# A change to a kernel

A Trainium2 kernel in Tile. Each change is traced through the code before it is run; then its result is given, and at the end why.

## The inputs

From the reference program:

~~~python
D_MODEL = 1024
BATCH = 1
SEQ = 128
DEPTH = 1
DEC_BATCH = 1
DEC_SEQ = 1024
PAST_LEN = 128
GRID_W = 64
CHUNK = 128
D_G = 1024
G_HEADS = 8
G_DIM = D_G // G_HEADS
D_RNN = 1024
LRU_HEADS = 16
LRU_DIM = D_RNN // LRU_HEADS
CONV_W = 4
CONV_PAD_L = 2
LRU_C = 8.0
D_FF = 4 * D_MODEL
N_MOD = 6
EPS = 1e-6
SPLITS = [D_G, 2 * D_G, 2 * D_G + D_RNN, 2 * D_G + 2 * D_RNN, 2 * D_G + 2 * D_RNN + D_MODEL]
IN_COLS = 2 * D_G + 2 * D_RNN + 2 * D_MODEL
kernel_name = "hybrid_gmlp_rglru_diffusion_step"
_drawn_inputs = setup_inputs
def setup_inputs(seed: int = 0) -> dict:
    key = jax.random.key(seed)
    ks = jax.random.split(key, 32)
    nrm = lambda k, s, sc: jax.random.normal(k, s, jnp.float32) * sc
    p_lam = jax.random.uniform(ks[20], (DEPTH, 2, D_RNN), jnp.float32, 0.9, 0.999)
    return {
        'x_prompt': nrm(ks[0], (BATCH, SEQ, D_MODEL), 1.0),
        'x_sample': nrm(ks[1], (DEC_BATCH, DEC_SEQ, D_MODEL), 1.0),
        'state_lru': nrm(ks[2], (DEC_BATCH, DEPTH, 2, D_RNN), 0.5),
        'c': nrm(ks[3], (DEC_BATCH, D_MODEL), 1.0),
        'c_ctx': nrm(ks[4], (D_MODEL,), 1.0),
        'w_ada': nrm(ks[5], (DEPTH, D_MODEL, N_MOD * D_MODEL), 0.5 * D_MODEL ** -0.5),
        'b_ada': nrm(ks[6], (DEPTH, N_MOD * D_MODEL), 0.01),
        'g_pre_mix': 1.0 + nrm(ks[7], (DEPTH, D_MODEL), 0.05),
        'g_post_mix': 1.0 + nrm(ks[8], (DEPTH, D_MODEL), 0.05),
        'g_pre_mlp': 1.0 + nrm(ks[9], (DEPTH, D_MODEL), 0.05),
        'g_post_mlp': 1.0 + nrm(ks[10], (DEPTH, D_MODEL), 0.05),
        'w_in': nrm(ks[11], (DEPTH, D_MODEL, IN_COLS), D_MODEL ** -0.5),
        'g_sgu': 1.0 + nrm(ks[12], (DEPTH, D_G), 0.05),
        'w_sp': nrm(ks[13], (DEPTH, G_HEADS, CHUNK, CHUNK), CHUNK ** -0.5),
        'b_sp': 1.0 + nrm(ks[14], (DEPTH, G_HEADS, CHUNK), 0.05),
        'conv_w': nrm(ks[15], (DEPTH, CONV_W, D_RNN), CONV_W ** -0.5),
        'conv_b': nrm(ks[16], (DEPTH, D_RNN), 0.01),
        'w_ra': nrm(ks[17], (DEPTH, 2, LRU_HEADS, LRU_DIM, LRU_DIM), LRU_DIM ** -0.5),
        'b_ra': nrm(ks[18], (DEPTH, 2, D_RNN), 0.1),
        'w_ri': nrm(ks[19], (DEPTH, 2, LRU_HEADS, LRU_DIM, LRU_DIM), LRU_DIM ** -0.5),
        'b_ri': nrm(ks[21], (DEPTH, 2, D_RNN), 0.1),
        'lam': jnp.log(p_lam) - jnp.log1p(-p_lam),
        'w_br_g': nrm(ks[22], (DEPTH, D_G, D_MODEL), D_G ** -0.5),
        'w_br_r': nrm(ks[23], (DEPTH, D_RNN, D_MODEL), D_RNN ** -0.5),
        'w_out': nrm(ks[24], (DEPTH, D_MODEL, D_MODEL), D_MODEL ** -0.5),
        'w_ff1': nrm(ks[25], (DEPTH, D_MODEL, D_FF), D_MODEL ** -0.5),
        'w_ff2': nrm(ks[26], (DEPTH, D_FF, D_MODEL), D_FF ** -0.5),
    }
def setup_inputs(seed=0):
    import zlib
    import numpy as np
    out = dict(_drawn_inputs(seed))
    spreads = {}
    factors = {'state_lru': 7.429,
     'g_post_mix': 4.33,
     'g_pre_mlp': 3.628,
     'g_post_mlp': 4.108,
     'g_sgu': 7.947,
     'b_sp': 8.0,
     'b_ra': 2.868}
    for name, (base, spread) in spreads.items():
        noise = np.random.default_rng([zlib.crc32(name.encode()), seed]).standard_normal(out[name].shape)
        drawn = base * np.exp(spread * noise) if base else spread * noise
        out[name] = __import__('jax').numpy.asarray(drawn.astype(out[name].dtype))
    for name, factor in factors.items():
        out[name] = (out[name] * factor).astype(out[name].dtype)
    return out
~~~

## The kernel

This version passes the check below. Parts that the changes do not touch are left out, as marked.

~~~python
from contextlib import ExitStack
import concourse.bass as bass
import concourse.tile as tile
from concourse import mybir
from concourse._compat import with_exitstack
from concourse.bass_isa import ReduceOp
F32 = mybir.dt.float32
F32R = mybir.dt.float32r
AF = mybir.ActivationFunctionType
ALU = mybir.AluOpType
PSUM = bass.MemoryType.PSUM
P = 128
D = 1024
KT = D // P
NS = 1024
NP = 128
NT = NS + NP
NTT = NT // P
CW = 384
NC3 = NT // CW
SLOTS = 48
V_CW, V_CB, V_BG, V_LAM, V_H0 = 0, 32, 40, 72, 88
V_GPM, V_GSG, V_C, V_GPL, V_BADA = 104, 112, 120, 136, 144
NV = 192
@with_exitstack
def tile_layer(ctx: ExitStack, tc: tile.TileContext, x, vec, rows, bsp, w_spT, ident_in, w_ada1, w_ada, w_in, w_gate,
               w_br_g, w_br_r, w_out, w_ff1, w_ff2, y_p, y_s, st_out):
    nc = tc.nc
    pe, act, dve, pool, sp = nc.tensor, nc.scalar, nc.vector, nc.gpsimd, nc.sync
    ctx.enter_context(tc.manual_schedule())
    cp = ctx.enter_context(tc.tile_pool(name="cp", bufs=1))
    up = ctx.enter_context(tc.tile_pool(name="up", bufs=SLOTS))
    cnt = [0]
    def U(name, dt=F32, shape=(P, NT)):
        cnt[0] += 1
        return up.tile(list(shape), dt, tag="u", name=f"{name}_{cnt[0]}")
    def C(name, shape, dt=F32):
        return cp.tile(list(shape), dt, tag=name, name=name)
    def f32(t):
        return t.bitcast(F32)
    def split(src, name, shape=(P, NT), eng=None):
        hi, lo = U(name + "h", F32R, shape), U(name + "l", F32R, shape)
        act.activation(hi, src, AF.Copy)
        (eng or dve).tensor_tensor(lo, src, f32(hi), op=ALU.subtract)
        return hi, lo
    def chunks(ap):
        return ap.rearrange("p (c n) -> p c n", c=NC3)
    d_mr = [tc.dram_tile([P, NT], F32, name=f"d_mr{j}") for j in range(KT)]
    d_yr = [tc.dram_tile([P, NT], F32, name=f"d_yr{j}") for j in range(KT - 1)]
    d_x1 = [tc.dram_tile([P, D], F32, name=f"d_xa{t}") for t in range(NTT)]
    d_mod = [[tc.dram_tile([1, D], F32, name=f"d_mod{m}{v}") for v in range(2)] for m in range(4)]
    V = C("V", [P, NV])
    ident = C("ident", [P, P])
    sp.dma_start(V, vec)
    sp.dma_start(ident, ident_in)
    expo = C("expo", [P, 16])
    pool.memset(expo, -0.5)
    sil = C("sil", [P, KT, 2])
    tmp16 = C("tmp16", [P, KT, 2])
    cv = V[:, V_C:V_C + 16].rearrange("p (v k) -> p k v", v=2)
    act.activation(tmp16, cv, AF.Tanh, scale=0.5)
    dve.scalar_tensor_tensor(sil, tmp16, 1.0, cv, op0=ALU.add, op1=ALU.mult)
    dve.tensor_scalar(sil, sil, 0.5, None, op0=ALU.mult)
    def rsqrt_mean(dst, ss, eps):
        pool.tensor_scalar(ss, ss, 1.0 / D, eps, op0=ALU.mult, op1=ALU.add)
        pool.tensor_tensor(dst, ss, expo[:, :dst.shape[-1]], op=ALU.pow)
    w_in_cols = {"u": 0, "xr": 16, "gr": 24, "ga": 32, "gb": 40}
    stream = []
    for j in range(KT):
        stream += [("xr", j), ("gr", j)]
    stream += [("gb", 0), ("gb", 1), ("gb", 2), ("gb", 3), ("gb", 4)]
    for j in range(KT):
        stream += [("br", j)] + ([("gb", j + 5)] if j + 5 < KT else [])
    stream += [("ga", j) for j in range(KT)]
    stream += [("u", j) for j in range(KT)]
    stream += [("bg", j) for j in range(KT)]
    stream += [("f1", j) for j in range(32)]
    def wsrc(kind, j):
        if kind in w_in_cols:
            return w_in[w_in_cols[kind] + j]
        return {"br": w_br_r, "bg": w_br_g, "f1": w_ff1}[kind][j]
    wraw, wconv, wopen = {}, {}, {}
    wpos = [0]
    def w_load(i):
        if i < len(stream) and i not in wraw:
            t = U("wr", F32, (P, D))
            sp.dma_start(t, wsrc(*stream[i]))
            wraw[i] = t
    def w_hi(i, eng=None):
        if i < len(stream) and i not in wconv:
            w_load(i)
            raw = wraw.pop(i)
            wraw[i] = None
            hi, lo = U("wh", F32R, (P, D)), U("wl", F32R, (P, D))
            if eng is None:
                act.activation(hi, raw, AF.Copy)
            else:
                eng.tensor_copy(hi, raw)
            wconv[i] = (hi, lo)
            wopen[i] = raw
    def w_lo(i, eng=None):
        if i in wopen:
            hi, lo = wconv[i]
            (eng or dve).tensor_tensor(lo, wopen.pop(i), f32(hi), op=ALU.subtract)
    def w_convert(i):
        w_hi(i)
        w_lo(i)
    def w_next(kind, j, ahead=True, load=True):
        i = wpos[0]
        assert stream[i] == (kind, j), (stream[i], kind, j)
        w_convert(i)
        wpos[0] += 1
        if load:
            w_load(i + 1)
            w_load(i + 2)
        if ahead:
            w_convert(i + 1)
        return wconv.pop(i)
    def kmm(ps, W, X, k, passes, cs=range(NC3)):
        for p in passes:
            w, v = ((W[0], 0), (W[0], 1), (W[1], 0))[p]
            for c in cs:
                pe.matmul(ps(c), w[:, k * P:(k + 1) * P], X[k][v](c), start=k == 0 and p == 0, stop=k == KT - 1 and p == 2)
    def colmm(ps, W, X, cs=range(NC3), ks=range(KT), between=None, at=()):
        n = 0
        for k in ks:
            for p in range(3):
                kmm(ps, W, X, k, (p,), cs)
                n += NC3
                if between is not None and n in at:
                    next(between)
    def acc(t):
        return lambda c: t[:, c * CW:(c + 1) * CW]
    A1B1 = C("A1B1", [P, 16, 2])
    B1, A1 = A1B1[:, 0:8, :], A1B1[:, 8:16, :]
    ss0, r0 = C("ss0", [P, 16]), C("r0", [P, 16])
    xT = [U("xT") for k in range(KT)]
    silp = U("silp", F32, (P, KT, P))
    pool.memset(silp, 0.0)
    dve.tensor_copy(silp[:, :, 0:2], sil)
    sils = U("sils", F32R, (P, KT, P))
# ... lines 142 to 145 left out
    for t in range(NTT):
        xt.append(U("x", F32, (P, D)))
        sp.dma_start(xt[t], x[t * P:(t + 1) * P, :])
    def ada1_load(g):
        for k in range(KT):
            wa[g, k] = U("wa", F32, (P, D))
            sp.dma_start(wa[g, k], w_ada1[g, k])
    ada1_load(0)
    def ada1_split(g, k, eng=None):
        return split(wa.pop((g, k)), "wa", (P, D), eng)
    def ada1_whole(k, pm):
        w = wa.pop((0, k))
        for q in range(2):
            pe.matmul(pm[q], silp[:, k, :], w[:, q * 512:(q + 1) * 512], start=k == 0, stop=False)
    def ada1(k, pm, w):
        for q in range(2):
            for i in range(2):
                pe.matmul(pm[q], sils[:, k, :], w[i][:, q * 512:(q + 1) * 512], start=k == 0 and i == 0,
                          stop=k == KT - 1 and i == 1)
    def ada1_rows(pm):
        mrow = U("mrow", F32, (4, 2, 512))
        dve.tensor_copy(mrow[:, 0, :], pm[0][:4, :])
        act.activation(mrow[:, 1, :], pm[1][:4, :], AF.Copy)
        return mrow
    def ada1_cols(g, mrow, pmt):
        for i in range(8):
            pe.transpose(pmt[:, i * 4:i * 4 + 4], mrow[:, i // 4, i % 4 * P:(i % 4 + 1) * P], ident[:4, :4])
        o = A1B1.rearrange("p (m g k) v -> p m g k v", m=2, g=2)[:, :, g]
        pt = pmt[:, :32].rearrange("p (m k w v) -> p m k w v", m=2, k=4, w=2)
        bias = V[:, V_BADA:V_BADA + 16].rearrange("p (m g k) -> p m g k", m=2, g=2)[:, :, g]
        dve.tensor_tensor(o, pt[:, :, :, 0], bias.unsqueeze(3).to_broadcast([P, 2, 4, 2]), op=ALU.add)
        dve.tensor_tensor(o, o, pt[:, :, :, 1], op=ALU.add)
        gain = V[:, V_GPM + g * 4:V_GPM + g * 4 + 4].unsqueeze(2).to_broadcast([P, 4, 2])
        dve.scalar_tensor_tensor(o[:, 1], o[:, 1], 1.0, gain, op0=ALU.add, op1=ALU.mult)
# ... lines 180 to 182 left out
    def small():
        lam = V[:, V_LAM:V_LAM + 16]
        act.activation(e1, lam, AF.Abs)
        act.activation(e1, e1, AF.Exp, scale=-1.0)
        dve.tensor_scalar(s1, e1, 2.0, None, op0=ALU.add)
        dve.reciprocal(s1, s1)
# ... lines 189 to 201 left out
    pq = pqs.enter_context(tc.tile_pool(name="pq", bufs=2, space=PSUM, reuse_waits="tile"))
    def P1(name):
        cnt[0] += 1
        return pq.tile([P, 512], F32, tag="p1", name=f"{name}_{cnt[0]}")
    pm1 = [P1("pm") for q in range(2)]
    def warm_up(n):
        for i in range(n):
            pe.matmul(pm1[0], sils[:, 0, :], sils[:, :4, :].rearrange("p k n -> p (k n)"), start=True, stop=True)
    with tc.tile_pool(name="p0", bufs=2, space=PSUM, reuse_waits="tile") as p0:
# ... lines 211 to 214 left out
        def x_norm(t):
            act.activation(junk[:, :D], xt[t], AF.Square, accum_out=ss0[:, t:t + 1])
            rsqrt_mean(r0[:, t:t + 1], ss0[:, t:t + 1], 1e-6)
        def x_scale(t):
            dve.tensor_scalar(xt[t], xt[t], r0[:, t:t + 1], None, op0=ALU.mult)
        pts = {}
        def x_transpose(c, ks):
            for k in ks:
                pts[c, k] = p0.tile([P, CW], F32, tag="pt", name=f"pt{c}_{k}", bufs=4)
                for t in range(3):
                    pe.transpose(pts[c, k][:, t * P:(t + 1) * P], xt[3 * c + t][:, k * P:(k + 1) * P], ident)
        def x_evict(c, ks):
            for k in ks:
                o, pt = xT[k][:, c * CW:(c + 1) * CW], pts.pop((c, k))
                if k % 3 == 1:
                    act.activation(o, pt, AF.Copy)
                else:
                    dve.tensor_copy(o, pt)
        pm = [p0.tile([P, 512], F32, tag="pm", name=f"pm{q}", bufs=2) for q in range(2)]
# ... lines 234 to 267 left out
        pmt = p0.tile([P, CW], F32, tag="pt", name="pmt", bufs=4)
        ada1_cols(0, mrow, pmt)
        warm_up(9)
    with tc.tile_pool(name="pa", bufs=2, space=PSUM, reuse_waits="tile") as pa:
        bank3 = [0]
        def P3(name):
            cnt[0] += 1
            bank3[0] ^= 1
            return pa.tile([P, NC3, 512], F32, tag=f"p3{bank3[0]}", name=f"{name}_{cnt[0]}", bufs=1)
        def pc(t):
            return lambda c: t[:, c, :CW]
        hT, X = [], []
        def modulate(k):
            h, hi, lo = xT[k], U("hh", F32R), U("hl", F32R)
            for v, s in ((0, slice(0, NS)), (1, slice(NS, NT))):
                A, B = A1[:, k, v:v + 1], B1[:, k, v:v + 1]
                for c in (slice(0, CW), slice(CW, NS)) if (k, v) == (0, 0) else (s,):
                    act.activation(hi[:, c], h[:, c], AF.Identity, scale=A, bias=B)
                dve.tensor_scalar(h[:, s], h[:, s], A, B, op0=ALU.mult, op1=ALU.add)
            dve.tensor_tensor(lo, h, f32(hi), op=ALU.subtract)
            xT[k] = None
            hT.append((hi, lo))
            X.append((acc(hi), acc(lo)))
        W0, W1 = w_next("xr", 0, ahead=False, load=False), w_next("gr", 0, ahead=False, load=False)
        px, pg = P3("xr"), P3("gr")
        def ada1_step(ks):
            for k in ks:
                ada1(k, pm1, ada1_split(1, k, pool if k % 2 else None))
        both = ((px, W0), (pg, W1))
        modulate(0)
        modulate(1)
        def k_both(k):
            for passes in ((0, 2), (1,)):
                for ps, W in both:
                    kmm(pc(ps), W, X, k, passes)
# ... lines 303 to 305 left out
        modulate(2)
        colmm(pc(px), W0, X, ks=(2,))
        ada1_step((4, 5))
        modulate(3)
# ... lines 310 to 315 left out
        modulate(4)
        colmm(pc(px), W0, X, ks=(3,))
        colmm(pc(pg), W1, X, ks=(3,))
        k_both(4)
        del mrow, silp, sils, pm
        for k in range(5, KT):
            modulate(k)
            colmm(pc(px), W0, X, ks=(k,))
            colmm(pc(pg), W1, X, ks=(k,))
        del W0, W1
        w_convert(2)
        def gate_hi(j):
            raw = U("gwr", F32, (P, 512))
            sp.dma_start(raw, w_gate[j])
            w = U("gw", F32R, (P, 1024))
            pool.tensor_copy(w[:, :512], raw)
            return raw, w
        def gate_lo(raw, w):
            dve.tensor_tensor(w[:, 512:], raw, f32(w[:, :512]), op=ALU.subtract)
            return w
        def col_matmul(kind, j, between=None, at=(), ahead=False):
            W = w_next(kind, j, ahead=ahead)
            ps = P3(kind)
            colmm(pc(ps), W, X, between=between, at=at)
            return ps
        def xr_evict(ps):
            xr = U("xr")
            act.activation(chunks(xr), ps[:, :, :CW], AF.Copy)
            return xr
        def conv(j, xr):
            xc = U("xc")
            w = lambda k: V[:, V_CW + k * 8 + j:V_CW + k * 8 + j + 1]
            dve.tensor_scalar(xc, xr, w(2), V[:, V_CB + j:V_CB + j + 1], op0=ALU.mult, op1=ALU.add)
            for s, e in ((0, NS), (NS, NT)):
                for k, d in ((0, -2), (1, -1), (3, 1)):
                    a, b = max(s, s - d), min(e, e - d)
                    dve.scalar_tensor_tensor(xc[:, a:b], xr[:, a + d:b + d], w(k), xc[:, a:b], op0=ALU.mult, op1=ALU.add)
            return xc
        def gates(j, gw, xs):
            th = []
            def steps():
                for d in range(2):
                    th.extend([U("th"), U("th")])
                    for h in range(2):
                        ps = P3("g")
                        bank3[0] ^= 1
                        i = d * 2 + h
                        for w in range(2):
                            for c in range(NC3):
                                pe.matmul(ps[:, c, :CW], gw[:, w * 512 + i * P:w * 512 + (i + 1) * P], acc(xs[h])(c),
                                          start=w == 0, stop=w == 1)
                        col = (d * KT + j) * 2 + h
                        o = slice(h * 64, h * 64 + 64)
                        for g in range(2):
                            q = slice(g * 64, g * 64 + 64)
                            act.activation(chunks(th[2 * d + (g ^ h)][o, :]), ps[q, :, :CW], AF.Tanh, scale=0.5,
                                           bias=hbg[q, col:col + 1])
                        yield
            return th, steps()
        def head_hi(xc, xs, h):
            o = slice(h * 64, h * 64 + 64)
            act.activation(xs[h][o, :], xc[o, :], AF.Copy)
        def head_lo(xc, xs):
            for h in range(2):
                o, r = slice(h * 64, h * 64 + 64), slice(64 - h * 64, 128 - h * 64)
                dve.tensor_tensor(xs[h][r, :], xc[o, :], f32(xs[h][o, :]), op=ALU.subtract)
        def decay_tanh(j, th, d):
            tp = U("tp")
            c = slice(d * 8 + j, d * 8 + j + 1)
            act.activation(tp, th[2 * d], AF.Tanh, scale=sp2[:, c], bias=sp2[:, c])
            return tp
        def decay_exp(j, th, d):
            c = slice(d * 8 + j, d * 8 + j + 1)
            act.activation(th[2 * d], th[2 * d], AF.Exp, scale=sp4n[:, c], bias=sp4n[:, c])
        def decay(th, tps):
            for d in range(2):
                a = th[2 * d]
                dve.scalar_tensor_tensor(a, a, 1.0, tps[d], op0=ALU.add, op1=ALU.mult)
                dve.tensor_scalar(a, a, -1.0, 1.0, op0=ALU.mult, op1=ALU.add)
        def norm_act(tps):
            ms = [U("m") for d in range(2)]
            for d in range(2):
                act.activation(ms[d], tps[d], AF.Sqrt, scale=0.25)
            return ms
        def scan(j, d, xc, th, m):
            a, thi = th[2 * d], th[2 * d + 1]
            dve.scalar_tensor_tensor(m, m, 2.5e-7, xc, op0=ALU.max, op1=ALU.mult)
            dve.scalar_tensor_tensor(m, thi, 1.0, m, op0=ALU.add, op1=ALU.mult)
            dve.scalar_tensor_tensor(m, a, 1.0, m, op0=ALU.add, op1=ALU.mult)
            for s, e in ((0, NS), (NS, NT)):
                init = V[:, V_H0 + d * 8 + j:V_H0 + d * 8 + j + 1] if s == 0 else 0.0
                o, aa, bb = thi[:, s:e], a[:, s:e], m[:, s:e]
                if d:
                    o, aa, bb = o[:, ::-1], aa[:, ::-1], bb[:, ::-1]
                dve.tensor_tensor_scan(o, aa, bb, init, op0=ALU.mult, op1=ALU.add)
            last = NS if d else NT - 1
            pool.tensor_copy(states[:, d * 8 + j:d * 8 + j + 1], thi[:, last:last + 1])
        def finish(j, th, eng):
            h = th[1]
            eng.tensor_tensor(h, h, th[3], op=ALU.add)
            y = U("yr")
            eng.tensor_tensor(y, h, gg.pop(j), op=ALU.mult)
            if j + 1 < KT:
                pool.dma_start(d_yr[j], y)
            else:
                yr[j] = y
        def gelu(ps):
            gg = U("gg")
            act.activation(chunks(gg), ps[:, :, :CW], AF.Gelu_apprx_tanh)
            return gg
        def gb_tanh(ps):
            t = U("tb")
            act.activation(chunks(t), ps[:, :, :CW], AF.Tanh, scale=0.5)
            return t
        yr, yrs = {}, []
        warm = C("warm", [P, 1])
        pool.memset(warm, 0.0)
        gg, xcs, tb = {}, {}, {}
        def yr_load(js):
            for j in js:
                yr[j] = U("yrl")
                sp.dma_start(yr[j], d_yr[j])
        def yr_split(js):
            for j in js:
                yrs.append(split(yr.pop(j), "yr"))
        raw, gw = gate_hi(0)
        w_hi(3)
        w_lo(3)
        small()
        gate_lo(raw, gw)
        xr = xr_evict(px)
        gg[0] = gelu(pg)
        del px, pg
        xc = conv(0, xr)
        xs = [U("xs", F32R), U("xs", F32R)]
        for h in range(2):
            head_hi(xc, xs, h)
        head_lo(xc, xs)
        pgr = prev = steps = late = None
        def inner(steps, j, th, tps, nxt):
            next(steps)
            if nxt:
                head_hi(*nxt, 0)
            yield
            next(steps)
            if nxt:
                head_hi(*nxt, 1)
            yield
            for s in steps:
                yield
        for j in range(KT + 1):
            more = j + 1 < KT
            kx, kg = ((("xr", j + 1), ("gr", j + 1)) if more else (("gb", 2 * (j + 1 - KT)), ("gb", 2 * (j + 1 - KT) + 1)))
            if pgr and j < KT:
                gg[j] = gelu(pgr)
            px = col_matmul(*kx, between=steps, at=(12, 30))
            if prev:
                xcp, thp, tps = prev
                for d in range(2):
                    tps.append(decay_tanh(j - 1, thp, d))
                for d in range(2):
                    decay_exp(j - 1, thp, d)
            if more:
                xr = xr_evict(px)
                xcn = conv(j + 1, xr)
                nxt = xcn, [U("xs", F32R), U("xs", F32R)]
            else:
                tb[kx[1]] = gb_tanh(px)
                nxt = None
            if prev:
                ms, tpp = norm_act(tps), tps
            act.activation(warm, warm, AF.Gelu_apprx_tanh)
            if j < KT:
                th, steps = gates(j, gw, xs)
                steps = inner(steps, j, th, [], nxt)
                del xs
            else:
                steps = None
            del px
            pgr = col_matmul(*kg, between=steps, at=(30, 54))
            i = wpos[0]
            w_hi(i, pool)
            w_lo(i)
            w_hi(i + 1, pool)
            if more:
                raw, gw = gate_hi(j + 1)
            if late:
                finish(*late)
                late = None
            if prev:
                decay(thp, tpp)
                scan(j - 1, 0, xcp, thp, ms[0])
                del tpp
            w_lo(i + 1)
            if more:
                gate_lo(raw, gw)
                del raw
                head_lo(*nxt)
            if prev:
                scan(j - 1, 1, xcp, thp, ms[1])
                late = j - 1, thp, pool if j < KT else dve
                del xcp, thp, ms
            if j == KT - 1:
                yr_load(range(3))
                tb[1] = gb_tanh(pgr)
                yr_split(range(3))
            if j < KT:
                prev = xc, th, []
                del th
            if more:
                xc, xs = nxt
            del nxt
        yr_load(range(3, KT - 1))
        tb[3] = gb_tanh(pgr)
        finish(*late)
        del xc, prev, pgr, xr, gw, xcn, steps, late, tps
        yr_split(range(3, KT - 1))
        tb[4] = gb_tanh(col_matmul("gb", 4))
        yr_split((KT - 1,))
        pst = P1("pst")
        pe.transpose(pst[:16, :P], states, ident)
        sto = C("sto", [16, P])
        act.activation(sto, pst[:16, :P], AF.Copy)
        sp.dma_start(st_out, sto)
        rowt = {}
        def ada_load(m, k):
            raw = U("wa", F32, (P, D))
            sp.dma_start(raw, w_ada[k * P:(k + 1) * P, (2 + m) * D:(3 + m) * D])
            return raw
        ada_ready = {}
        ada_sums, ada_rows = [], []
        def ada_row():
            for m, v, t in ada_rows:
                sp.dma_start(d_mod[m][v], t[0:1, :])
            ada_rows.clear()
            if ada_sums:
                m, v, t = ada_sums.pop(0)
                o = U("adr", F32, (P, D))
                pool.partition_all_reduce(o, t, P, ReduceOp.add)
                ada_rows.append((m, v, o))
        def ada_steps():
            raws = [ada_load(0, k) for k in range(2)]
            yield
            for i in range(16):
                m = i // 4
                if i % 4 == 0:
                    a = [U("ada", F32, (P, D)) for v in range(2)]
                for k, raw in enumerate(raws):
                    for v in range(2):
                        sc = sil[:, i % 4 * 2 + k, v:v + 1]
                        if i % 4 == 0 and k == 0:
                            dve.tensor_scalar(a[v], raw, sc, None, op0=ALU.mult)
                        else:
                            dve.scalar_tensor_tensor(a[v], raw, sc, a[v], op0=ALU.mult, op1=ALU.add)
                raws, raw = None, None
# ... lines 571 to 575 left out
                yield
        ada = ada_steps()
        next(ada)
        wv = {}
        def wv_load(h, k):
            raw = U("wvr", F32, (P, 512))
            sp.dma_start(raw, w_in[48 + h * 4 + k // 2, :, (k % 2) * 512:(k % 2 + 1) * 512])
            w = U("wv", F32R, (P, 1024))
            act.activation(w[:, :512], raw, AF.Copy)
            dve.tensor_tensor(w[:, 512:], raw, f32(w[:, :512]), op=ALU.subtract)
            wv[h, k] = w
        Y = [(acc(h), acc(l)) for h, l in yrs]
        for j in range(KT):
            W = w_next("br", j)
            ps = P3("br")
            colmm(pc(ps), W, Y)
            mr = U("mr")
            dve.scalar_tensor_tensor(chunks(mr), chunks(tb.pop(j)), 1.0, ps[:, :, :CW], op0=ALU.add, op1=ALU.mult)
            sp.dma_start(d_mr[j], mr)
            ada_row()
            next(ada)
            if j + 5 < KT:
                tb[j + 5] = gb_tanh(col_matmul("gb", j + 5, ahead=True))
                ada_row()
                next(ada)
        del Y, yrs, mr
        tha = []
        def ga_matmul(j):
            W = w_next("ga", j)
            ps = P3("ga")
            colmm(pc(ps), W, X)
            t = U("ta")
            act.activation(chunks(t), ps[:, :, :CW], AF.Tanh, scale=0.5)
            tha.append(t)
        ga_matmul(0)
        ada_row()
        next(ada)
        for k in range(4):
            wv_load(0, k)
        ga_matmul(1)
        for k in range(4, KT):
            wv_load(0, k)
        ada_row()
        next(ada)
        vt = []
        ssv, rv = C("ssv", [P, KT, NTT]), C("rv", [P, 16])
        for h in range(2):
            vt += [U("v", F32, (P, NTT, P)) for g in range(4)]
            for t in range(NTT):
                if h == 0 and t < KT:
                    wv_load(1, t)
                ps = P1("pv")
                for k in range(KT):
                    xh, xl = hT[k][0][:, t * P:(t + 1) * P], hT[k][1][:, t * P:(t + 1) * P]
                    pe.matmul(ps, xh, wv[h, k][:, :512], start=k == 0, stop=False)
                    pe.matmul(ps, xh, wv[h, k][:, 512:], start=False, stop=False)
                    pe.matmul(ps, xl, wv[h, k][:, :512], start=False, stop=k == KT - 1)
                for g in range(4):
                    act.activation(vt[h * 4 + g][:, t, :], ps[:, g * P:(g + 1) * P], AF.Gelu_apprx_tanh)
            for g in range(h * 4, h * 4 + 4):
                jk = U("jk", F32, (P, NTT, P))
                act.activation(jk, vt[g], AF.Square)
                dve.reduce_sum(ssv[:, g, :], jk, axis=mybir.AxisListType.X)
        wv.clear()
        ssum = C("ssum", [P, NTT])
        wsp = U("wsp", F32, (P, KT, P))
        sp.dma_start(wsp, w_spT)
        bspt = U("bsp", F32, (P, KT, P))
        sp.dma_start(bspt, bsp.to_broadcast([P, KT * P]).rearrange("p (g q) -> p g q", g=KT))
        for j in range(2, KT):
            ga_matmul(j)
            ada_row()
            next(ada, None)
            if j == 2:
                dve.reduce_sum(ssum, ssv.rearrange("p g t -> p t g"), axis=mybir.AxisListType.X)
                rsqrt_mean(rv[:, :NTT], ssum, 1e-6)
            for g in ((0, 1, 2) if j == 2 else (j,)):
                dve.tensor_tensor(vt[g], vt[g], rv[:, :NTT].unsqueeze(2).to_broadcast([P, NTT, P]), op=ALU.mult)
        yg, ygs = [], []
        def yg_split(gs):
            for g in gs:
                ygs.append(split(yg[g], "yg"))
                yg[g] = None
        for g in range(KT):
            pss = P3("s")
            for n in range(NTT):
                pe.matmul(pss[:, n // 3, (n % 3) * P:(n % 3 + 1) * P], vt[g][:, n, :], wsp[:, g, :], start=True, stop=True)
            vt[g] = None
            s = U("s")
            act.activation(chunks(s), pss[:, :, :CW], AF.Copy, scale=V[:, V_GSG + g:V_GSG + g + 1])
            s3 = s.rearrange("p (n q) -> p n q", n=NTT)
            dve.tensor_tensor(s3, s3, bspt[:, g:g + 1, :].to_broadcast([P, NTT, P]), op=ALU.add)
            W = w_next("u", g)
# ... lines 669 to 672 left out
            gu = U("gu")
            act.activation(chunks(gu), ps[:, :, :CW], AF.Gelu_apprx_tanh)
            dve.tensor_tensor(s, s, gu, op=ALU.mult)
            yg.append(s)
            del s, s3, gu
        del wsp, bspt, X, hT
        yg_split(range(4, KT))
        Y = [(acc(h), acc(l)) for h, l in ygs]
        GRP = ((0, 3), (3, 6), (6, 8))
        def KC(name):
            return [[[U(name + "h", F32R, (P, 3, CW)), U(name + "l", F32R, (P, 3, CW))] for c in range(NC3)] for g in range(3)]
        def kc(T, k, c, w):
            return T[k // 3][c][w][:, k % 3, :]
        wo = {}
        def wo_load(h, k):
            raw = U("wor", F32, (P, 512))
            sp.dma_start(raw, w_out[k * P:(k + 1) * P, h * 512:(h + 1) * 512])
            w = U("wo", F32R, (P, 1024))
            act.activation(w[:, :512], raw, AF.Copy)
            dve.tensor_tensor(w[:, 512:], raw, f32(w[:, :512]), op=ALU.subtract)
            wo[h, k] = w
        mg = [None] * 3
        mrl = {0: None}
        def mr_load(j):
            mrl[j] = U("mrl")
            sp.dma_start(mrl[j], d_mr[j])
        mr_load(0)
        for j in range(KT):
            last = j == KT - 1
            W = w_next("bg", j, ahead=not last, load=not last)
            if j >= KT - 3:
                for k in ((0, 1), (2, 3), (4, 5, 6, 7))[j - KT + 3]:
                    wo_load(0, k)
            if j + 1 < KT:
                mr_load(j + 1)
            ps = P3("bg")
            colmm(pc(ps), W, Y)
            t = tha[j]
            tha[j] = None
            dve.scalar_tensor_tensor(chunks(t), chunks(t), 1.0, ps[:, :, :CW], op0=ALU.add, op1=ALU.mult)
            dve.tensor_tensor(t, t, mrl.pop(j), op=ALU.add)
            if j % 3 == 0:
                mg[j // 3] = [[U("mgh", F32R, (P, 3, CW)), U("mgl", F32R, (P, 3, CW))] for c in range(NC3)]
            for c in range(NC3):
                act.activation(kc(mg, j, c, 0), acc(t)(c), AF.Copy)
                dve.tensor_tensor(kc(mg, j, c, 1), acc(t)(c), f32(kc(mg, j, c, 0)), op=ALU.subtract)
        del Y, ygs, t
    pqs.close()
    with tc.tile_pool(name="pb", bufs=8, space=PSUM, reuse_waits="tile") as pb:
        def P1(name):
            cnt[0] += 1
            return pb.tile([P, 512], F32, tag="p1", name=f"{name}_{cnt[0]}")
# ... lines 725 to 727 left out
        for v in range(2):
            for m in (1, 2):
                sp.dma_start(AB2[:, (m - 1) * 2 + v, :], d_mod[m][v].rearrange("o (k p) -> p (o k)", p=P))
        def grow(m, v):
            t, b, g = (U("grow", F32, (P, D)) for i in range(3))
            i = 0 if m == 0 else 1
            sp.dma_start(t, d_mod[m][v].to_broadcast([P, D]))
            sp.dma_start(b, rows[i:i + 1, :].to_broadcast([P, D]))
            sp.dma_start(g, rows[i + 2:i + 3, :].to_broadcast([P, D]))
            dve.tensor_tensor(t, t, b, op=ALU.add)
            dve.tensor_tensor(t, t, g, op=ALU.mult)
            return t
        sse, rse = C("sse", [P, 2 * NTT, 2]), C("rse", [P, 2 * NTT])
        h2 = [[None] * NC3 for _ in range(3)]
        def x_load(t):
            xx = U("xe", F32, (P, D))
            sp.dma_start(xx, x[t * P:(t + 1) * P, :])
            return xx
        xe = {0: x_load(0), 1: x_load(1)}
        def finish_e(t, xn):
            c, o = t // 3, (t % 3) * P
            v = 1 if t == NTT - 1 else 0
            if t % 3 == 0:
                for g in range(3):
                    h2[g][c] = [U("h2h", F32R, (P, 3, CW)), U("h2l", F32R, (P, 3, CW))]
            hf = U("h2f", F32, (P, KT, P))
            for g, (k0, k1) in enumerate(GRP):
# ... lines 755 to 757 left out
                for k in range(k0, k1):
                    act.activation(hf[:, k, :], ps[:, (k - k0) * P:(k - k0 + 1) * P], AF.Identity,
                                   scale=A2[v][:, k:k + 1], bias=B2[v][:, k:k + 1])
                dst = [h2[g][c][w][:, :k1 - k0, o:o + P] for w in range(2)]
                act.activation(dst[0], hf[:, k0:k1, :], AF.Copy)
                dve.tensor_tensor(dst[1], hf[:, k0:k1, :], f32(dst[0]), op=ALU.subtract)
        PRE = 2
        X2 = [((lambda c, k=k: kc(h2, k, c, 0)), (lambda c, k=k: kc(h2, k, c, 1))) for k in range(KT)]
        def pf(ps):
            return lambda c: ps[c][:, :CW]
        pend = None
        for t in range(NTT):
# ... lines 770 to 784 left out
            for h in range(2):
# ... lines 786 to 791 left out
                act.activation(jk[:, h * 512:(h + 1) * 512], ps[h], AF.Square, accum_out=sse[:, t, h:h + 1])
                if t == NTT - 1 and h == 0:
                    del w
                    for k in range(KT):
                        del wo[0, k]
                    for i in range(PRE):
                        w_convert(wpos[0] + i)
            if t % 3 == 2:
                for g in range(3):
                    mg[g][c] = None
            if t == NTT - 1:
                wo.clear()
                del w
            G = G1p if t == NTT - 1 else G1
            dve.tensor_tensor(sse[:, t, 0:1], sse[:, t, 0:1], sse[:, t, 1:2], op=ALU.add)
            rsqrt_mean(rse[:, t:t + 1], sse[:, t, 0:1], 4e-6)
            xx = xe.pop(t)
            for h in range(2):
                s = slice(h * 512, (h + 1) * 512)
                dve.scalar_tensor_tensor(jk[:, s], ps[h], rse[:, t:t + 1], G[:, s], op0=ALU.mult, op1=ALU.mult)
            dve.tensor_tensor(xx, xx, jk, op=ALU.add)
            sp.dma_start(d_x1[t], xx)
            if pend is not None:
                finish_e(*pend)
            act.activation(jk, xx, AF.Square, accum_out=sse[:, NTT + t, 0:1])
            rsqrt_mean(rse[:, NTT + t:NTT + t + 1], sse[:, NTT + t, 0:1], 1e-6)
            xn = U("xn", F32, (P, D))
            act.activation(xn, xx, AF.Copy, scale=rse[:, NTT + t:NTT + t + 1])
            pend = (t, xn)
            del xx, jk
        del G1, G1p, G
        pre = []
        for i in range(PRE):
            W = w_next("f1", i, ahead=False)
            ps = [P1("pf") for c in range(NC3)]
            if i == PRE - 1:
                colmm(pf(ps), W, X2, cs=(0,))
                w_convert(wpos[0])
                finish_e(*pend)
                colmm(pf(ps), W, X2, cs=(1,))
            else:
                colmm(pf(ps), W, X2, cs=range(2))
            pre.append((W, ps))
        del pend, xn
        for W, ps in pre:
            colmm(pf(ps), W, X2, cs=(2,))
        pre = [ps for W, ps in pre]
        del W
        NH = 32
        accs = [None] * NTT
        ssf, rf, ssl = C("ssf", [P, NTT]), C("rf", [P, NTT]), C("ssl", [P, 2])
        def ff1(i):
            if i < PRE:
                ps = pre[i]
            else:
                W = w_next("f1", i)
                ps = [P1("pf") for c in range(NC3)]
                colmm(pf(ps), W, X2)
            f = U("f")
            for c in range(NC3):
                act.activation(f[:, c * CW:(c + 1) * CW], ps[c][:, :CW], AF.Relu)
            dve.tensor_tensor(f, f, f, op=ALU.mult)
            return split(f, "f")
        def w2_load(i):
            raw = U("w2r", F32, (P, D))
            sp.dma_start(raw, w_ff2[i * P:(i + 1) * P, :])
            hi, lo = U("w2h", F32R, (P, D)), U("w2l", F32R, (P, D))
            act.activation(hi, raw, AF.Copy)
            dve.tensor_tensor(lo, raw, f32(hi), op=ALU.subtract)
            return hi, lo
        x1l = {}
        def x1_load(t):
            x1l[t] = U("xl", F32, (P, D))
            sp.dma_start(x1l[t], d_x1[t])
        def norm_sum(t):
            a, u = accs[t], U("ag", F32, (P, D))
            jk = U("jk", F32, (P, D))
            act.activation(jk, a, AF.Square, accum_out=ssf[:, t:t + 1])
            rsqrt_mean(rf[:, t:t + 1], ssf[:, t:t + 1], 1e-6)
            dve.tensor_tensor(u, a, G2p if t == NTT - 1 else G2, op=ALU.mult)
            accs[t] = u
        def norm_out(t):
            u, xl = accs[t], x1l.pop(t)
            if t + 3 < NTT:
                x1_load(t + 3)
            dve.scalar_tensor_tensor(xl, u, rf[:, t:t + 1], xl, op0=ALU.mult, op1=ALU.add)
            sp.dma_start(y_p if t == NTT - 1 else y_s[t * P:(t + 1) * P, :], xl)
        def norm_last(t):
            a, xl, jk, u = accs[t], x1l.pop(t), U("jk", F32, (P, D)), U("ag", F32, (P, D))
            def half(h):
                s = slice(h * 512, (h + 1) * 512)
                act.activation(jk[:, s], a[:, s], AF.Square, accum_out=ssl[:, h:h + 1])
                dve.tensor_tensor(u[:, s], a[:, s], G2p[:, s], op=ALU.mult)
            def out():
                pool.tensor_tensor(ssf[:, t:t + 1], ssl[:, 0:1], ssl[:, 1:2], op=ALU.add)
                rsqrt_mean(rf[:, t:t + 1], ssf[:, t:t + 1], 1e-6)
                for h in range(2):
                    s = slice(h * 512, (h + 1) * 512)
                    dve.scalar_tensor_tensor(xl[:, s], u[:, s], rf[:, t:t + 1], xl[:, s], op0=ALU.mult, op1=ALU.add)
                    sp.dma_start(y_p[:, s], xl[:, s])
# ... lines 892 to 924 left out
        def ff2_mm(ps, f, w, t, h, start, stop):
            fh, fl = (v[:, t * P:(t + 1) * P] for v in f)
            wh, wl = (v[:, h * 512:(h + 1) * 512] for v in w)
            pe.matmul(ps, fh, wh, start=start, stop=False)
            pe.matmul(ps, fh, wl, start=False, stop=False)
            pe.matmul(ps, fl, wh, start=False, stop=stop)
        groups = [(2 * i, 2 * i + 1) for i in range(14)] + [tuple(range(28, 32))]
        prev = None
# ... lines 933 to 948 left out
def kernel(**inputs):
# ... lines 950 to 952 left out
    I = {k: np.asarray(v) for k, v in inputs.items()}
    def ch(a):
        return a.reshape(-1, KT, P).transpose(2, 0, 1).reshape(P, -1)
    def cols(w):
        k, n = w.shape
        return w.reshape(k // P, P, n // P, P).transpose(2, 1, 0, 3).reshape(n // P, P, k)
    br, bi = I["b_ra"][0].reshape(2, KT, 2, 64), I["b_ri"][0].reshape(2, KT, 2, 64)
# ... lines 960 to 967 left out
    wv = w_in[:, D:2 * D].reshape(KT // 2, 2, P, 2, 512).transpose(3, 0, 2, 1, 4).reshape(KT, P, D)
# ... lines 969 to 992 left out
    args = [nc.dram_tensor(k, a.shape, mybir.dt.from_np(a.dtype), kind="ExternalInput").ap() for k, a in arrays.items()]
    outs = (("y_p", (NP, D)), ("y_s", (NS, D)), ("st_out", (16, P)))
    args += [nc.dram_tensor(n, s, F32, kind="ExternalOutput").ap() for n, s in outs]
# ... lines 996 to 1000 left out
~~~

## The check

Each version is built for the chip and then run in the instruction-level simulator with its race detector on. The run must end, and the outputs must be finite and agree with the reference within bounds. A version can fail by a data race, a semaphore race, a deadlock, NaN or inf, wrong values, a read of memory that it has not written, or a refusal by the build. The simulator fills memory that was never written with NaN and refuses most reads of bytes that still belong to an earlier tile. Tile gives a tile its slot at its first write; tiles of one tag take their slots in the order in which the code first writes them, while other ready work may be reordered; a deadlock over slots is found when the kernel is built.

## Change 1, to the kernel above

~~~diff
--- before.py
+++ after.py
@@ -47,6 +47,7 @@
         return ap.rearrange("p (c n) -> p c n", c=NC3)
     d_mr = [tc.dram_tile([P, NT], F32, name=f"d_mr{j}") for j in range(KT)]
     d_yr = [tc.dram_tile([P, NT], F32, name=f"d_yr{j}") for j in range(KT - 1)]
+    d_tb = [tc.dram_tile([P, NT], F32, name=f"d_tb{j}") for j in range(KT)]
     d_x1 = [tc.dram_tile([P, D], F32, name=f"d_xa{t}") for t in range(NTT)]
     d_mod = [[tc.dram_tile([1, D], F32, name=f"d_mod{m}{v}") for v in range(2)] for m in range(4)]
     V = C("V", [P, NV])
@@ -67,11 +68,10 @@
     w_in_cols = {"u": 0, "xr": 16, "gr": 24, "ga": 32, "gb": 40}
     stream = []
     for j in range(KT):
-        stream += [("xr", j), ("gr", j)]
-    stream += [("gb", 0), ("gb", 1), ("gb", 2), ("gb", 3), ("gb", 4)]
-    for j in range(KT):
-        stream += [("br", j)] + ([("gb", j + 5)] if j + 5 < KT else [])
-    stream += [("ga", j) for j in range(KT)]
+        stream += [("xr", j), ("gr", j)] + ([("gb", j - 1)] if j else [])
+    stream += [("gb", KT - 1)] + [("ga", j) for j in range(4)]
+    stream += [("br", j) for j in range(KT)]
+    stream += [("ga", j) for j in range(4, KT)]
     stream += [("u", j) for j in range(KT)]
     stream += [("bg", j) for j in range(KT)]
     stream += [("f1", j) for j in range(32)]
@@ -410,27 +410,30 @@
                 dve.tensor_tensor_scan(o, aa, bb, init, op0=ALU.mult, op1=ALU.add)
             last = NS if d else NT - 1
             pool.tensor_copy(states[:, d * 8 + j:d * 8 + j + 1], thi[:, last:last + 1])
-        def finish(j, th, eng):
+        def finish(j, th):
             h = th[1]
-            eng.tensor_tensor(h, h, th[3], op=ALU.add)
+            dve.tensor_tensor(h, h, th[3], op=ALU.add)
             y = U("yr")
-            eng.tensor_tensor(y, h, gg.pop(j), op=ALU.mult)
+            dve.tensor_tensor(y, h, gg.pop(j), op=ALU.mult)
             if j + 1 < KT:
-                pool.dma_start(d_yr[j], y)
+                sp.dma_start(d_yr[j], y)
             else:
                 yr[j] = y
         def gelu(ps):
             gg = U("gg")
             act.activation(chunks(gg), ps[:, :, :CW], AF.Gelu_apprx_tanh)
             return gg
-        def gb_tanh(ps):
-            t = U("tb")
+        def gate_tanh(ps, name):
+            t = U(name)
             act.activation(chunks(t), ps[:, :, :CW], AF.Tanh, scale=0.5)
             return t
+        def gb_tanh(j, ps):
+            sp.dma_start(d_tb[j], gate_tanh(ps, "tb"))
+        tha = []
         yr, yrs = {}, []
         warm = C("warm", [P, 1])
         pool.memset(warm, 0.0)
-        gg, xcs, tb = {}, {}, {}
+        gg, xcs = {}, {}
         def yr_load(js):
             for j in js:
                 yr[j] = U("yrl")
@@ -465,9 +468,7 @@
                 yield
         for j in range(KT + 1):
             more = j + 1 < KT
-            kx, kg = ((("xr", j + 1), ("gr", j + 1)) if more else (("gb", 2 * (j + 1 - KT)), ("gb", 2 * (j + 1 - KT) + 1)))
-            if pgr and j < KT:
-                gg[j] = gelu(pgr)
+            kx, kg = (("xr", j + 1), ("gr", j + 1)) if more else (("gb", j), ("ga", 0)) if j < KT else (("ga", 1), ("ga", 2))
             px = col_matmul(*kx, between=steps, at=(12, 30))
             if prev:
                 xcp, thp, tps = prev
@@ -478,9 +479,13 @@
             if more:
                 xr = xr_evict(px)
                 xcn = conv(j + 1, xr)
+                del xr
                 nxt = xcn, [U("xs", F32R), U("xs", F32R)]
             else:
-                tb[kx[1]] = gb_tanh(px)
+                if j < KT:
+                    gb_tanh(j, px)
+                else:
+                    tha.append(gate_tanh(px, "ta"))
                 nxt = None
             if prev:
                 ms, tpp = norm_act(tps), tps
@@ -493,12 +498,12 @@
                 steps = None
             del px
             pgr = col_matmul(*kg, between=steps, at=(30, 54))
-            i = wpos[0]
-            w_hi(i, pool)
-            w_lo(i)
-            w_hi(i + 1, pool)
             if more:
-                raw, gw = gate_hi(j + 1)
+                gg[j + 1] = gelu(pgr)
+                w_convert(wpos[0])
+            else:
+                tha.append(gate_tanh(pgr, "ta"))
+            del pgr
             if late:
                 finish(*late)
                 late = None
@@ -506,18 +511,26 @@
                 decay(thp, tpp)
                 scan(j - 1, 0, xcp, thp, ms[0])
                 del tpp
-            w_lo(i + 1)
+            if more:
+                raw, gw = gate_hi(j + 1)
+                pgb = col_matmul("gb", j)
+                gb_tanh(j, pgb)
+                del pgb
+            i = wpos[0]
+            w_hi(i)
+            w_lo(i)
+            w_hi(i + 1)
             if more:
                 gate_lo(raw, gw)
                 del raw
                 head_lo(*nxt)
+            w_lo(i + 1)
             if prev:
                 scan(j - 1, 1, xcp, thp, ms[1])
-                late = j - 1, thp, pool if j < KT else dve
+                late = j - 1, thp
                 del xcp, thp, ms
             if j == KT - 1:
                 yr_load(range(3))
-                tb[1] = gb_tanh(pgr)
                 yr_split(range(3))
             if j < KT:
                 prev = xc, th, []
@@ -526,11 +539,10 @@
                 xc, xs = nxt
             del nxt
         yr_load(range(3, KT - 1))
-        tb[3] = gb_tanh(pgr)
         finish(*late)
-        del xc, prev, pgr, xr, gw, xcn, steps, late, tps
+        del xc, prev, gw, xcn, steps, late, tps
         yr_split(range(3, KT - 1))
-        tb[4] = gb_tanh(col_matmul("gb", 4))
+        tha.append(gate_tanh(col_matmul("ga", 3), "ta"))
         yr_split((KT - 1,))
         pst = P1("pst")
         pe.transpose(pst[:16, :P], states, ident)
@@ -585,38 +597,37 @@
             dve.tensor_tensor(w[:, 512:], raw, f32(w[:, :512]), op=ALU.subtract)
             wv[h, k] = w
         Y = [(acc(h), acc(l)) for h, l in yrs]
+        tbl = {}
+        def tb_load(j):
+            if j < KT:
+                tbl[j] = U("tbl")
+                sp.dma_start(tbl[j], d_tb[j])
+        def ada_step():
+            ada_row()
+            next(ada, None)
+        tb_load(0)
         for j in range(KT):
             W = w_next("br", j)
+            tb_load(j + 1)
             ps = P3("br")
             colmm(pc(ps), W, Y)
             mr = U("mr")
-            dve.scalar_tensor_tensor(chunks(mr), chunks(tb.pop(j)), 1.0, ps[:, :, :CW], op0=ALU.add, op1=ALU.mult)
+            dve.scalar_tensor_tensor(chunks(mr), chunks(tbl.pop(j)), 1.0, ps[:, :, :CW], op0=ALU.add, op1=ALU.mult)
             sp.dma_start(d_mr[j], mr)
-            ada_row()
-            next(ada)
-            if j + 5 < KT:
-                tb[j + 5] = gb_tanh(col_matmul("gb", j + 5, ahead=True))
-                ada_row()
-                next(ada)
+            ada_step()
+            if j % 2 == 0:
+                ada_step()
+            if j >= KT - 4:
+                for k in range(2 * (j - KT + 4), 2 * (j - KT + 4) + 2):
+                    wv_load(0, k)
         del Y, yrs, mr
-        tha = []
         def ga_matmul(j):
             W = w_next("ga", j)
             ps = P3("ga")
             colmm(pc(ps), W, X)
-            t = U("ta")
-            act.activation(chunks(t), ps[:, :, :CW], AF.Tanh, scale=0.5)
-            tha.append(t)
-        ga_matmul(0)
-        ada_row()
-        next(ada)
-        for k in range(4):
-            wv_load(0, k)
-        ga_matmul(1)
-        for k in range(4, KT):
-            wv_load(0, k)
-        ada_row()
-        next(ada)
+            tha.append(gate_tanh(ps, "ta"))
+        ga_matmul(4)
+        ada_step()
         vt = []
         ssv, rv = C("ssv", [P, KT, NTT]), C("rv", [P, 16])
         for h in range(2):
@@ -624,6 +635,8 @@
             for t in range(NTT):
                 if h == 0 and t < KT:
                     wv_load(1, t)
+                if h == 1 and t in (1, 4, 7):
+                    ada_step()
                 ps = P1("pv")
                 for k in range(KT):
                     xh, xl = hT[k][0][:, t * P:(t + 1) * P], hT[k][1][:, t * P:(t + 1) * P]
@@ -632,24 +645,24 @@
                     pe.matmul(ps, xl, wv[h, k][:, :512], start=False, stop=k == KT - 1)
                 for g in range(4):
                     act.activation(vt[h * 4 + g][:, t, :], ps[:, g * P:(g + 1) * P], AF.Gelu_apprx_tanh)
+            for k in range(KT):
+                del wv[h, k]
             for g in range(h * 4, h * 4 + 4):
                 jk = U("jk", F32, (P, NTT, P))
                 act.activation(jk, vt[g], AF.Square)
                 dve.reduce_sum(ssv[:, g, :], jk, axis=mybir.AxisListType.X)
-        wv.clear()
         ssum = C("ssum", [P, NTT])
         wsp = U("wsp", F32, (P, KT, P))
         sp.dma_start(wsp, w_spT)
         bspt = U("bsp", F32, (P, KT, P))
         sp.dma_start(bspt, bsp.to_broadcast([P, KT * P]).rearrange("p (g q) -> p g q", g=KT))
-        for j in range(2, KT):
+        for j in range(5, KT):
             ga_matmul(j)
-            ada_row()
-            next(ada, None)
-            if j == 2:
+            ada_step()
+            if j == 5:
                 dve.reduce_sum(ssum, ssv.rearrange("p g t -> p t g"), axis=mybir.AxisListType.X)
                 rsqrt_mean(rv[:, :NTT], ssum, 1e-6)
-            for g in ((0, 1, 2) if j == 2 else (j,)):
+            for g in range(3 * (j - 5), min(3 * (j - 4), KT)):
                 dve.tensor_tensor(vt[g], vt[g], rv[:, :NTT].unsqueeze(2).to_broadcast([P, NTT, P]), op=ALU.mult)
         yg, ygs = [], []
         def yg_split(gs):
~~~

### Trace

1. The diff, in its order.
 - New DRAM tiles `d_tb[0..7]`.
 - Stream order: `gb j-1` after each pair from j=1, then gb7, ga0-3, br0-7, ga4-7.
 - `finish` moves from pool to dve, and its store to sp.
 - `gate_tanh` replaces the tanh copies, `gb_tanh` stores to `d_tb`, and `tha` starts early.
 - Main loop: new kx/kg, `gg[j+1]` made earlier, an extra "gb" column on the p3 tags, weight conversions on act, `del xr`.
 - After the loop: ga3 instead of gb4.
 - br loop: `tb_load`, `ada_step`, and `wv_load(0, k)` for j>=4, all on tag "u" (48 slots).
 - v loop: three ada steps, and `del wv[h, k]`.
 - Last ga loop: runs from 5, with new g ranges.

2. Stream indices. w_next is called xr0, gr0; j=0: xr1, gr1, gb0; j=3: xr4, gr4, gb3; j=6: xr7, gr7, gb6; j=7: gb7, ga0; j=8: ga1, ga2; then ga3, br0..7, ga4, ga5..7. The stream list is the same sequence, so its assertion holds.

3. Banks. Does a gate step take a bank still being read? `P3` toggles and gates toggle back, so a gate uses the bank opposite the running column. With px at j=4 running, the opposite bank held gb3, whose tanh is emitted before px. In the gr column the opposite bank held xr, which was evicted by `xr_evict`. Both reads precede the gate in the code, and Tile orders tile reuse. Closed.

4. Data in DRAM. `gb_tanh(j, ..)` writes d_tb[0..6] at j=0..6 and d_tb[7] at j=7; reads start with `tb_load(0)` after the loop. `finish(5)` runs at j=7 before `yr_load(range(3))`; `finish(6)` runs at j=8 before `yr_load(range(3, 7))`. These are tracked tiles with their dependencies waited on. The Trainium skill's DMA page warns that one queue does not order a read after a write; the tracked semaphore does.

5. Values. `finish` now has SBUF operands on dve, which is legal. `gg[j+1]` is made from gr j+1 in iteration j, and `finish` pops the proper j. g ranges are 0-2, 3-5, 6-7: all eight. ada steps: 12 in br, 1 at ga4, 3 in v, 3 in ga5-7 = 19, as before (11+2+6). `tha` is appended ga0..ga7 in order. Closed.

6. Slots in the main loop. Counted to last access (the old code kept names such as `pgr` bound across reuse of its bank and passed, so a bound name does not hold a slot). Middle trip, during the gr column: hT 16, xc 3, xs 4, gw 1, th_{j-1} 4, late th 2, gg 3, tps 2, ms 2, th_j 2, weights 4 = 43. `gg[j+1]` makes 44, and `finish` adds a y. The limit is 48. Last trips: at j=7, hT 16, yrs growing to 6, one ta; the total is about 43. Closed.

7. Slots entering the br loop. hT 16 (last read by the u columns), yrs 16 (last read by br7), tha 4 (ga0-3, last read in the bg loop). That is 36 fixed slots until br7's matmuls. At most 12 remain for weights, tbl, mr, ada and wv.

8. ada load. Lines 571-575 of `ada_steps` are left out. Printed: two raws are loaded before the first yield, and each group of four steps owns two `a` tiles. The sums pass through `ada_sums`, and each `ada_row` that pops a sum makes an `o`. If, as the first yield suggests, the next raws are loaded before each yield, this is 4 tiles inside a group, and 6 just after a group changes (a1 pending, o0, two new a, two raws).

9. Trip j=0: fixed 36, ada raws 2, tbl0 1, W 2, raws 2, new hi/lo 2 = 45. Fits. Trip j=3, after steps 4 and 5: ada 6, tbl3 1, weights 6 = 49 at the write of `lo`. Is that already a deadlock? br3's matmuls need only W3 and Y, and the PE can run them while `lo` waits, so W3's two slots come back. 47. Closed.

10. Trip j=4 ends with steps 7 and 8 and `wv_load(0,0)`, `wv_load(0,1)`: two lasting tiles, which are last read by the pv matmuls. Trip j=5 at `lo`: 36 + wv 2 + tbl5 1 + weights 6 + ada 4 = 49, less W5's two by the PE = 47. It continues.

11. End of trip j=5, after step 9 (`ada_row` pops one sum, the new group starts): 36 + wv 2 + tbl6 1 + W6 2 + raw br7 1 + ada 6 = 48. `wv_load(0,2)` needs a raw; the PE can run br6 and free W6: 46. Raw 47, w 48, raw released 47. `wv_load(0,3)`: raw 48, then w needs slot 49.

12. Can any queued work release one?
 - yrs needs br7, whose W is unconverted and itself needs two slots.
 - tbl6 is released by the stt into `mr`, which needs a slot.
 - a1 is released by a reduce into a new `o`.
 - o0's store sits on sp behind the ga4 raw load, which needs a slot.
 - The ada raws are read on dve behind the wv subtraction that is waiting.
 - hT and tha are read much later.
 
 First writes of one tag keep code order, and `tc.manual_schedule()` keeps each engine's instructions in the order written, so none of these can pass. The cycle closes.

13. Does the finding rest on 6 for ada? Take 4: after wv3, 36 + 4 + tbl6 1 + raw br7 1 + 4 = 46, with W6 already given back. In `w_next("br", 6)`: raw ga4 47, hi of br7 48, lo of br7 49. `lo` itself reads raw br7 and hi, and Y is held until br7 runs with this `lo`. Stuck again. Only an ada footprint under 4 would escape, and two a tiles are certain.

14. Later places, briefly. The v loop has yrs gone: hT 16, tha 5, wv up to 16, vt 4 is 41 before weights and ada, tight but after the failure. Column and row indices there are unchanged.

15. Weighing. Order, values, banks and DRAM traffic all close. The early `wv_load(0, k)` inside the br loop keeps lasting tiles beside hT, yrs and four ta. Demand passes 48 around br5/br6, while the only large release, Y, waits behind br7's conversion. Forecast: a deadlock over slots of tag "u", found at build. The remaining doubt is the unprinted part of `ada_steps`.

Verdict before the run: it deadlocks (chance of passing: 14 in 100).

### Result

The version deadlocked.

~~~text
DeadlockException: Deadlock detected!
Tile wv_467_4269 (needed by I-4270, InstActivation from kernel.py::596) is waiting for a slot of tag 'u' of pool 'up' (bufs=48); all of that tag's slots are held by ada_427_3951, ada_460_4252, ada_461_4253, adr_459_4250, hh_56_448, hh_58_456, hh_68_531, hh_74_563, hh_84_614, hh_86_657, hh_88_682, hh_90_707, hl_57_449, hl_59_457, hl_69_532, hl_75_564, hl_85_615, hl_87_658, hl_89_683, hl_91_708, ta_341_3282, ta_364_3431, ta_369_3513, ta_390_3645, tbl_456_4172, wa_462_4258, wa_463_4260, wr_453_4166, wv_450_4158, wv_452_4163, wv_465_4264, wvr_466_4267, yrh_350_3318, yrh_352_3322, yrh_354_3326, yrh [cut]
If the tiles on a line above must be live at the same time, raise bufs= for their tag or give some of them another tag.
  line 1009, in kernel: with tile.TileContext(nc) as tc:
~~~

## Trying a fix

Steps 11 and 12 found it: `wv_467` is slot 49, the tile for `wv_load(0, 3)`. Holders include `wv_450`, `wv_452`, `wv_465`, `wvr_466` and six ada tiles; the list is cut in yrh. Lasting wv tiles must wait for Y's release; the later v loop needs the same recount.

~~~diff
--- before.py
+++ after.py
@@ -618,8 +618,7 @@
             if j % 2 == 0:
                 ada_step()
-            if j >= KT - 4:
-                for k in range(2 * (j - KT + 4), 2 * (j - KT + 4) + 2):
-                    wv_load(0, k)
         del Y, yrs, mr
+        for k in range(KT):
+            wv_load(0, k)
         def ga_matmul(j):
             W = w_next("ga", j)
@@ -636,5 +635,5 @@
                 if h == 0 and t < KT:
                     wv_load(1, t)
-                if h == 1 and t in (1, 4, 7):
+                if h == 0 and t in (1, 3, 5):
                     ada_step()
                 ps = P1("pv")
~~~

Without wv, br at `lo` needs 36 + 1 + 6 + 6 = 49, less the two of W that the PE returns. The v loop would need hT 16, ta 5, vt 4, weights 3, wv 16, raw 1, ada 6 = 51. Steps moved to `h == 0` likely leave ada 2 by `t == 7`, so 47. The nineteen steps remain. The risk is the left-out ada lines and the one-slot margin in the v loop. Chance of passing: 77 in 100.

The patched version passed the check.

The run confirms that both edits together fit the slots and keep the values; it was not run on a chip. The patch cures the deadlock but takes back one part of the change: `wv_load(0, k)` stands after the br loop again. "must wait for Y's release" is too strong: parking the `ta` tiles in DRAM, like `d_tb`, would also free slots. Neither hunk ran alone; the 51 and 47 rest on left-out ada lines.

## Why change 1 failed

The rule, from the message and Tile's slot order, is that a first write waits for a slot and later first writes of the tag wait behind it. A tile's release helps only if it needs no write in that line. Before the change, `wv_load(0, k)` stood after `del Y, yrs, mr`, behind the matmuls that release the sixteen yrs, and no `ta` tile lived through the br loop.

On a chip. The build stops while the instructions are being ordered, so no program exists and nothing reaches a chip.

The trace in hindsight. Steps 11 and 12 decided it, and both hold. Step 8 rested on the left-out lines of `ada_steps`; the printed holders settle its doubt in favour of six, so step 13's alternative of four was not needed. Step 14 stopped at 41 "before weights and ada". Carried on with weights 3, the estimated ada 6 and a raw 1, that sum is 51, which is why the patched version also moves three ada steps to `h == 0`; no run showed whether the v loop would have stopped without that. The build came past the main loop counted in step 6. The pass of the patched version bears out the order, bank and value claims of steps 3 to 5 as far as the check goes.

To carry over. When a change prefetches lasting tiles inside a loop on a shared tag, add them to every tile that lives until the loop's end, at the trip where side work such as a new accumulator group peaks. Then check whether the tile that would release the most still needs a new slot of that tag itself, and recount the later loops where tiles made earlier are still held.
